# A change to a kernel

A Trainium2 kernel in raw Bass. Each change is traced through the code before it is run; then its result is given, and at the end why.

## The inputs

From the reference program:

~~~python
D_MODEL = 1024
BATCH = 1
SEQ = 256
DEPTH = 2
N_MIXERS = 2
NORM_EPS = 1e-6
GDN_K_HEADS = 8
GDN_V_HEADS = 16
GDN_HEAD_K = 128
GDN_HEAD_V = 128
GDN_CONV = 4
GDN_CHUNK = 64
GDN_QK = GDN_K_HEADS * GDN_HEAD_K
GDN_V = GDN_V_HEADS * GDN_HEAD_V
GDN_CONV_DIM = 2 * GDN_QK + GDN_V
GDN_PROJ = GDN_CONV_DIM + GDN_V + 2 * GDN_V_HEADS
SC_WIDTH = 2 * D_MODEL
SC_CONV = 3
SC_PROJ = 4 * SC_WIDTH
N_GDN_LAYERS = (DEPTH + 1) // 2
N_SC_LAYERS = DEPTH // 2
DEPTH_2 = 1
RET_HEADS = D_MODEL // 256
RET_QK_DIM = D_MODEL
RET_V_DIM = 2 * D_MODEL
RET_HEAD_QK = RET_QK_DIM // RET_HEADS
RET_HEAD_V = RET_V_DIM // RET_HEADS
RET_CHUNK = 128
ROPE_BASE = 10000.0
GN_EPS = 1e-5
CONV_DIM = D_MODEL
CONV_WIDTH = 31
LN_EPS = 1e-5
RMS_EPS = 1e-6
IN_SPLITS = (RET_QK_DIM, RET_QK_DIM, RET_V_DIM, RET_V_DIM, CONV_DIM, CONV_DIM, CONV_DIM, D_MODEL, D_MODEL)
IN_WIDTH = sum(IN_SPLITS)
_drawn_inputs = setup_inputs
def setup_inputs(seed=0):
    out = dict(first_inputs(seed))
    for name, value in second_inputs(seed + 1).items():
        if name != "x":
            out[name + "_2"] = value
    return out
def setup_inputs(seed=0):
    import zlib
    import numpy as np
    out = dict(_drawn_inputs(seed))
    spreads = {}
    factors = {'b_ada_2': 4.65,
     'pre_norm_g_2': 8.0,
     'conv_b_2': 23.637,
     'conv_ln_g_2': 8.0,
     'conv_ln_b_2': 42.948,
     'post_norm_g_2': 8.0}
    for name, (base, spread) in spreads.items():
        noise = np.random.default_rng([zlib.crc32(name.encode()), seed]).standard_normal(out[name].shape)
        drawn = base * np.exp(spread * noise) if base else spread * noise
        out[name] = __import__('jax').numpy.asarray(drawn.astype(out[name].dtype))
    for name, factor in factors.items():
        out[name] = (out[name] * factor).astype(out[name].dtype)
    return out
~~~

## The kernel

This version passes the check below. Parts that the changes do not touch are left out, as marked.

~~~python
import math
from contextlib import ExitStack
import numpy as np
import concourse.bass as bass
from concourse import mybir
F32 = mybir.dt.float32
F32R = mybir.dt.float32r
I32 = mybir.dt.int32
ACT = mybir.ActivationFunctionType
ALU = mybir.AluOpType
AX_X = mybir.AxisListType.X
P = 128
SEQ = 256
NT = SEQ // P
D = 1024
KT = D // P
KH2 = KT // 2
# ... lines 18 to 43 left out
CC = 256
# ... lines 45 to 51 left out
FIRST_BANK = {"conv_out": 2, "w_out": 2}
OUT_PIECES = 2
HANDED = [name for before, name in zip(ORDER, ORDER[1:]) if READ_BY[name] != READ_BY[before]]
FIRST = {}
# ... lines 56 to 62 left out
assert COUNT["sc_in"] == 4 * KT
# ... lines 64 to 69 left out
def build(nc, x_in, pre_norm_w, post_norm_w, gdn_w_in, gdn_conv_w, gdn_A_log, gdn_dt_bias, gdn_norm_w, gdn_w_out,
# ... lines 71 to 73 left out
    with ctx:
        def sem(name):
            return ctx.enter_context(nc.semaphore(name))
# ... lines 77 to 79 left out
        def at(name, offset, shape, dt=F32):
            return nc.alloc_sbuf_tensor_at(name, shape, dt, offset=offset)
# ... lines 82 to 89 left out
                n *= s
            return at(name, room(n), shape, dt)
        K = 1024
        o_raw = top[0]
        raw = [new(f"w_raw{s}", [P, KT, CC]) for s in range(RING)]
        w_hi = [new(f"w_hi{s}", [P, KH2, CC], F32R) for s in range(4)]
# ... lines 96 to 102 stand in the diff
        const = new("const", [P, C_LOW + 1, P])
        ident, ones = const[:, C_ID, :], const[:, C_ONE, :]
        o_row = room(4 * K)
        row = at("row", o_row, [P, D])
        nw_col = new("nw_col", [P, 1])
        par = new("par", [P, 4, P])
# ... lines 109 to 124 left out
        xn = at("xn", o_ar, [P, NT, D])
        hx = at("hx", o_ar + 8 * K, [P, KT, SEQ])
        junk = at("junk", o_ar + 8 * K, [P, NT, D])
        vecs = at("vecs", o_ada + 4 * K, [P, 4, P])
        qkvT = at("qkvT", o_ar, [P, 4 * KT, SEQ])
        zo = at("zo", o_ar + 32 * K, [P, NT, GV])
        PT = at("PT", o_ar + 48 * K, [P, NT, VH, P])
        cacc = [at(f"cacc{s}", o_yT + (24 + 2 * s) * K, [P, 2, SEQ]) for s in range(2)]
        sq = [at(f"sq{s}", o_yT + (28 + 2 * s) * K, [P, 2, SEQ]) for s in range(2)]
        ba_raw = at("ba_raw", o_ar + 32 * K, [P, KT, P])
        ba_hi = at("ba_hi", o_ar + 36 * K, [P, KT, P], F32R)
        ba_lo = at("ba_lo", o_ar + 40 * K, [P, KT, P], F32R)
        gz, gl, gs = (at(f"gate{s}", o_ar + (44 + s) * K, [P, SEQ]) for s in range(3))
# ... lines 138 to 143 left out
        S = [qkvT[:, 0:VH, 0:P], S1[:, :, :]]
# ... lines 145 to 151 left out
        kdec, R, U, V, s1 = (at(n, o_hT + 2 * s * K, [P, HG, P]) for s, n in enumerate(("kdec", "R", "U", "V", "s1")))
        qS = [at(f"qS{q}", o_hT + (10 + 2 * q) * K, [P, HG, P]) for q in range(2)]
        osq = [at("osq0", o_hT + 14 * K, [P, HG, P]), at("osq1", o_ada + 4 * K, [P, HG, P])]
        sc_u = at("sc_u", o_ar + 16 * K, [P, 2, SEQ])
        sc_cu = at("sc_cu", o_ar + 18 * K, [P, 2, SEQ])
        sc_v = at("sc_v", o_ar + 20 * K, [P, 2, SEQ])
# ... lines 158 to 163 stand in the diff
        qkT = at("qkT", o_q, [P, 2 * KT, SEQ])
        vt = at("vt", o_q + 16 * K, [P, NT, 2 * D])
        o_t = o_q + 32 * K
        st = at("st", o_t, [P, RH, 3 * P])
        glu, rp1, rp2 = (at(n, o_t + 2 * s * K, [P, 2, SEQ]) for s, n in enumerate(("glu", "rp1", "rp2")))
        lnm = at("lnm", o_t + 7 * K, [P, 2, SEQ])
        cT_hi, cT_lo = at("cT_hi", o_ar, [P, KT, SEQ], F32R), at("cT_lo", o_q + 24 * K, [P, KT, SEQ], F32R)
# ... lines 171 to 177 left out
        pos_i = at("pos_i", o_ar + 28 * K, [P, SEQ], I32)
        ang, turn = at("ang", o_ar + 29 * K, [P, SEQ]), at("turn", o_ar + 30 * K, [P, 2, SEQ])
        gdiag = at("gdiag", o_q, [P, KT, P])
        ln_sum = [at(f"ln_sum{s}", o_t + (9 + 2 * s) * K, [P, 2, SEQ]) for s in range(2)]
        psum = ctx.enter_context(nc.psum_tensor("psum", [P, 8, 512], F32))
        def bank(b, inner=SEQ):
            return psum[:, b, :].rearrange("p (a n) -> p a n", n=inner)
        raw_ready = [sem(f"raw_ready{s}") for s in range(RING)]
        hi_ready, lo_ready = sem("hi_ready"), sem("lo_ready")
        half_done = sem("half_done")
        bank_free = sem("bank_free")
# ... lines 189 to 191 left out
        vecs_loaded, small_loaded, ba_loaded, rope_loaded = (
            sem(n) for n in ("vecs_loaded", "small_loaded", "ba_loaded", "rope_loaded"))
# ... lines 194 to 226 left out
            sem(n) for n in ("w6_done", "z6_ready", "s6_done", "s6_ready"))
        kdec_ready, u_done, u_ready, o0_done, s1_done, s1_ready = (
            sem(n) for n in ("kdec_ready", "u_done", "u_ready", "o0_done", "s1_done", "s1_ready"))
        ks_done, r_ready, qs_ready, vn_done, vn_ready, o1_done = (
            sem(n) for n in ("ks_done", "r_ready", "qs_ready", "vn_done", "vn_ready", "o1_done"))
        oa_ready, ob_ready, osqa_ready, osqb_ready, o_var = (
# ... lines 233 to 240 stand in the diff
        rp_step = sem("rp_step")
        sco_done, st_ready, ro_done, gn_step, gn_ready = (
            sem(n) for n in ("sco_done", "st_ready", "ro_done", "gn_step", "gn_ready"))
        rg_ready = sem("rg_ready")
        ln_sum_step = sem("ln_sum_step")
# ... lines 246 to 277 left out
        def _(sp):
# ... lines 279 to 282 left out
            def chunk(g, slot, src, wait=True):
                if wait:
                    sp.wait_ge(lo_ready, g * 2 - 2 * (RING - 1))
                o = raw[slot][:, :, :] if src.shape[-1] == CC else wide(raw[slot])
                sp.dma_start(o, src).then_inc(raw_ready[slot], 16)
            def phase(name, where, with_ada=False, start=0, of=cols):
                g0 = FIRST[name]
# ... lines 290 to 411 left out
            for t in range(NT):
                for q in range(OUT_PIECES):
                    c = slice(q * D // OUT_PIECES, (q + 1) * D // OUT_PIECES)
# ... lines 415 to 419 left out
        def _(pe):
            def product(o, l_hi, l_lo, r_hi, r_lo, start, stop):
                pe.matmul(o, l_hi, r_hi, start=start, stop=False, skip_group_check=True)
                pe.matmul(o, l_hi, r_lo, start=False, stop=False, skip_group_check=True)
                return pe.matmul(o, l_lo, r_hi, start=False, stop=stop, skip_group_check=True)
            def chunk(i, g0, j, b, a_hi, a_lo, k0, channels, part, operand=None):
                o = bank(b)
                if part is None:
                    pe.wait_ge(bank_free, i * 4 + (g0 + j + 1))
                elif part == 0:
                    pe.wait_ge(bank_free, i * 4 + (g0 + j + 2))
                for h in range(2):
                    s = j % 2 * 2 + h
                    pe.wait_ge(lo_ready, i * 8 + (2 * (g0 + j) + h + 1))
                    for m in range(2):
                        mine = slice(m * P, (m + 1) * P)
                        for k in range(KH2):
                            ka = k0 + h * KH2 + k
                            if operand is not None and m == 0 and k % 2 == 0:
                                ready, before = operand
                                pe.wait_ge(ready, before + (h * KH2 + k) // 2 + 1)
                            first = m == 0 and h == 0 and k == 0 and part != 1
                            last = h == 1 and k == KH2 - 1 and part != 0
                            if channels:
                                mm = product(o[:, m, :], w_hi[s][:, k, mine], w_lo[s][:, k, mine], a_hi[:, ka, :], a_lo[:, ka, :], first, last)
# ... lines 445 to 450 stand in the diff
                    ka = k + 2 * h + e
                    mm = product(psum[:, b + m, :], a_hi[:, ka, mine], a_lo[:, ka, mine], wide(w_hi[s])[:, e, :], wide(w_lo[s])[:, e, :],
                                 start and h == 0 and e == 0, stop and h == 1 and e == 1)
                return mm
            def wide_half(g, h, b, a_hi, a_lo, k, start, stop, operand=None):
                if operand is not None:
                    pe.wait_ge(operand[0], operand[1] + k // 2 + h + 1)
                pe.wait_ge(lo_ready, 2 * g + h + 1)
                for m in range(NT):
                    mm = wide_piece(g, h, m, b, a_hi, a_lo, k, start, stop)
                mm.then_inc(half_done, 1)
            def wide_last(g, b, a_hi, a_lo, k, operand=None):
                for m in range(NT):
                    for h in range(2):
                        if m == 0:
                            if operand is not None:
                                pe.wait_ge(operand[0], operand[1] + k // 2 + h + 1)
                            pe.wait_ge(lo_ready, 2 * g + h + 1)
                        mm = wide_piece(g, h, m, b, a_hi, a_lo, k, False, True)
                        if m:
                            mm.then_inc(half_done, 1)
                        elif h:
                            mm.then_inc(first_done, 1)
            def wide_phase(name, a_hi, a_lo, operand=None, beside=None, upto=None):
                g0 = FIRST[name]
                for c in range(upto or COUNT[name]):
                    g = g0 + c
                    if c % 2 == 0:
                        pe.wait_ge(bank_free, g + 2)
                    if name == ORDER[-1] and c == COUNT[name] - 1:
                        wide_last(g, (FIRST_BANK[name] + c - 1) % 4, hT_hi, hT_lo, KH2)
                        return
                    b = 4 if name == "z" and c >= Z_AHEAD - 1 else (FIRST_BANK.get(name, 0) + c - c % 2) % 4
                    for h in range(2):
                        wide_half(g, h, b, a_hi, a_lo, c % 2 * KH2, c % 2 == 0, c % 2 == 1, operand if c < 2 else None)
                    if beside is not None:
                        beside(c)
            def wide_deep(name, a_hi, a_lo, operand, start=0):
                g0 = FIRST[name]
                for c in range(start, COUNT[name]):
                    if c % 4 == 0:
                        pe.wait_ge(bank_free, g0 + c // 2 + 2)
                    if c == COUNT[name] - 1:
                        wide_last(g0 + c, c // 4 * 2, a_hi, a_lo, c % 4 * KH2)
                        return
                    for h in range(2):
                        wide_half(g0 + c, h, c // 4 * 2, a_hi, a_lo, c % 4 * KH2, c % 4 == 0, c % 4 == 3, operand if c < 4 else None)
            def phase(name, a_hi, a_lo, channels, deep=False, operand=None, beside=None, loop_beside=None):
                g0 = FIRST[name]
                if name in HANDED and ORDER[ORDER.index(name) - 1] in DEEP:
                    pe.wait_ge(bank_free, 4 + g0)
                if deep:
# ... lines 503 to 509 stand in the diff
                        if beside is not None:
                            beside(4 * i + j)
                        if i_beside is not None:
                            loop_beside(i_beside, j)
                if beside is not None:
                    for i in range(COUNT[name] // 4):
                        step(i)
                elif loop_beside is not None:
# ... lines 518 to 527 left out
            def pre_norm(n, fill=(0, 0)):
                for t in range(NT):
                    keep_clock(fill[t])
                    for k in range(KT):
                        if k % KH2 == 0:
                            pe.wait_ge(xn_ready, (NT * n + t) * 2 + k // KH2 + 1)
# ... lines 534 to 538 left out
            pe.transpose(psum[:, 7, 0:2 * KT], vecs[0:2 * KT, 1, :], ident[0:2 * KT, 0:2 * KT]).then_inc(small_turned, 1)
            pe.wait_ge(taps_loaded, 16)
            pe.transpose(psum[:, 3, 0:P], vecs[:, 0, :], ident).then_inc(small_turned, 1)
            pre_norm(0)
            def squares(n):
                pe.wait_ge(sq_ready, n + 1)
                for m in range(2):
                    for t in range(NT):
                        col = n // 4 * (NT * KH) + t * KH + 2 * (n % 4) + m
                        mm = pe.matmul(psum[:, 7, col:col + 1], sq[n % 2][:, m, t * P:(t + 1) * P], ones[:, 0:1], start=True, stop=True)
# ... lines 549 to 573 left out
            def beside_qkv(c):
# ... lines 575 to 600 left out
                if c == 10:
                    pe.wait_ge(nb_ready, 1)
                    pe.wait_ge(e_ready, 4)
                    pe.transpose(psum[0:NT * VH, 6, 0:P], nb[:, :, :].rearrange("p t n -> p (t n)"), ident).then_inc(small_turned, 1)
# ... lines 605 to 631 left out
            def level5_w(n):
                p, c = GROUPS[n]
                if n == 0:
                    pe.wait_ge(bank_free, 4 + FIRST["z"] + Z_AHEAD - 1)
# ... lines 636 to 677 left out
            def apply(p, stage):
# ... lines 679 to 683 left out
                if stage == 1:
# ... lines 685 to 688 left out
                    if p == 1:
                        pe.wait_ge(bank_free, 4 + FIRST["gdn_out"])
# ... lines 691 to 726 left out
            for r in range(ROUNDS):
                if r < 8:
                    level5_w(r)
                if r < 4:
                    g, h, m = FIRST["z"] + Z_AHEAD, r // 2, r % 2
                    pe.wait_ge(lo_ready, 2 * g + h + 1)
                    mm = wide_piece(g, h, m, 4, hT_hi, hT_lo, KH2, False, True)
                    if m:
                        mm.then_inc(half_done, 1)
# ... lines 736 to 830 left out
        def _(act):
# ... lines 832 to 842 left out
            def chunks(name, each=None, unroll=False, ahead=0, held=0, upto=None):
                g0 = FIRST[name]
# ... lines 845 to 896 left out
            def y_norm(n, name):
                mid, last = COUNT[name] // 2 - 1, COUNT[name] - 1
                b0 = FIRST_BANK.get(name, 0)
                def each(i, j, done):
                    c = 4 * i + j
                    if c == mid:
                        y_square(n, b0, 0, 0)
                        y_square(n, b0, 0, 1).then_inc(bank_free, COUNT[name] // 2)
                    if c == last:
# ... lines 906 to 912 left out
                        y_square(n, b, 1, 1).then_inc(bank_free, COUNT[name] // 2)
                        act.wait_ge(bank_free, 4 + FIRST[name] + COUNT[name])
# ... lines 915 to 942 left out
            def silu(c):
                act.wait_ge(bank_free, 4 + c + 1)
                act.activation(qkvT[:, 2 * QKV[c]:2 * QKV[c] + 2, :], cacc[c % 2][:, :, :], ACT.Silu).then_inc(qkv_ready, 1)
# ... lines 946 to 952 left out
            for c in range(COUNT["qkv"]):
                split_hi(0, 0, c + 1, 1)
                if c == 6:
                    act.wait_ge(l2_sum, KT // 2)
                    act.activation(lnss[:, :, :].rearrange("p t n -> p (t n)"), psum[:, 7, 0:NT * KH], ACT.Ln, bias=eps_r[:, :]).then_inc(lnss_ready, 1)
# ... lines 958 to 960 left out
                if c == 11:
                    act.wait_ge(small_turned, 4)
                    act.activation(nbT[:, :], psum[0:NT * VH, 6, 0:P], ACT.Copy).then_inc(nbT_ready, 1)
                act.wait_ge(half_done, 2 * c + 6)
# ... lines 965 to 970 left out
                if c == 1:
                    act.wait_ge(ba_loaded, 32)
                    act.activation(ba_hi[:, :, :], ba_raw[:, :, :], ACT.Copy).then_inc(ba_hi_ready, 1)
# ... lines 974 to 977 left out
                if c == 3:
# ... lines 979 to 981 left out
                    act.activation(bg[0:VH, :], psum[0:VH, 6, 0:SEQ], ACT.Sigmoid).then_inc(beta_ready, 1)
# ... lines 983 to 990 left out
            def beside_z(i, j, done):
# ... lines 992 to 994 left out
                if j % 2:
                    act.wait_ge(half_done, done)
                    act.activation(zo[:, :, c // 2 * CW2:(c // 2 + 1) * CW2], psum[:, j - 1:j + 1, :], ACT.Silu).then_inc(bank_free, 2)
# ... lines 998 to 1005 left out
                if c == 0:
                    for n in range(2):
                        act.wait_ge(k_turned, n + 1)
                        act.activation(ktok[:, HG * n:HG * (n + 1), :], bank(5 + n, P), ACT.Copy).then_inc(ktok_ready, 1)
# ... lines 1010 to 1019 left out
            def level6(n):
                p, c = GROUPS[n]
                act.wait_ge(s6_done, n + 1)
                act.activation(S[c][0:2 * BS, HG * p:HG * (p + 1), 2 * BS:P], bank(3, 2 * BS)[0:2 * BS, 0:HG, :], ACT.Copy).then_inc(s6_ready, 1)
            def apply(p, stage):
                b0, b1 = (bank(b - 2 * (p % 2), P) for b in (6, 7))
                if stage == 1:
                    act.wait_ge(u_done, p + 1)
                    act.activation(U[:, :, :], b0, ACT.Copy).then_inc(u_ready, 1)
                if stage == 2:
# ... lines 1030 to 1034 left out
                    act.activation(s1[:, :, :], b0, ACT.Copy).then_inc(s1_ready, 1)
                if stage == 3:
# ... lines 1037 to 1039 left out
                    for a in range(HG):
                        h = HG * p + a
                        i = act.activation(qS[p % 2][:, a, :], b1[:, a, :], ACT.Copy, scale=eg[:, 1, h:h + 1])
                    i.then_inc(qs_ready, 1)
                if stage == 4:
                    act.wait_ge(vn_done, p + 1)
                    act.activation(V[:, :, :], b0, ACT.Copy).then_inc(vn_ready, 1)
# ... lines 1047 to 1051 left out
                if stage == 6:
                    hs = slice(HG * p, HG * (p + 1))
                    act.wait_ge(o_var, p + 1)
                    act.activation(o_rs[:, :, hs], o_ss[:, :, hs], ACT.Sqrt).then_inc(o_std, 1)
            def turn_y(q):
                for kp in (2 * q, 2 * q + 1):
                    act.wait_ge(yT_turned, kp + 1)
                    act.activation(yT_hi[:, 2 * kp:2 * kp + 2, :], bank(2 + kp % 2), ACT.Copy, scale=nw_col[:, :]).then_inc(yhi_ready, 1)
            for r in range(ROUNDS):
                if r == 4:
                    act.wait_ge(half_done, 4 + 2 * FIRST["gdn_out"])
                    act.activation(zo[:, :, 3 * CW2:4 * CW2], psum[:, 4:6, :], ACT.Silu).then_inc(bank_free, 2)
# ... lines 1064 to 1072 left out
                    level6(r - 3)
                for at_r, j, h in OUT_SPLITS:
                    if r == at_r:
                        split_hi(FIRST["gdn_out"], 0, j, h)
            chunks("gdn_out", y_norm(0, "gdn_out"), unroll=True, ahead=2, held=1)
            pre_norm(1, lambda k: gain1[:, KT + k:KT + k + 1])
# ... lines 1079 to 1097 stand in the diff
            def beside_sc_out(i, j, done):
                halves(i, j, done)
                if i == 1 and j == 0:
                    act.wait_ge(ang_ready, 1)
                    act.activation(trig[:, :, :], turn[:, :, :], ACT.Sin).then_inc(trig_ready, 1)
                    act.activation(warm[:, 0:1], eps_r[:, :], ACT.Sqrt)
# ... lines 1104 to 1106 left out
            def glu_each(i, j, done):
                if j % 2 == 0:
                    act.wait_ge(half_done, done)
# ... lines 1110 to 1112 left out
            def tokens_out(dst, func):
                def each(i, j, done):
                    if j % 2:
                        act.wait_ge(half_done, done)
                        act.activation(dst[:, :, bass.ds(i * 1024 + j // 2 * CW2, CW2)], psum[:, j - 1:j + 1, :], func).then_inc(bank_free, 2)
                return each
            def channels_out(dst, func):
                def each(i, j, done):
                    act.wait_ge(half_done, done)
                    act.activation(dst[:, bass.ds(i * 8 + 2 * j, 2), :], bank(j), func).then_inc(bank_free, 1)
                return each
            chunks("v", tokens_out(vt, ACT.Copy))
            z_ret = tokens_out(zr, ACT.Silu)
            def group_norm(h):
# ... lines 1127 to 1131 left out
                for t in range(NT):
# ... lines 1133 to 1135 left out
                    act.activation(og[t][:, :], psum[:, 4 + n % 4, :], ACT.Identity, scale=grs[:, t:t + 1], bias=gnm[:, t:t + 1]).then_inc(gn_ready, 1)
# ... lines 1137 to 1148 left out
            def split_two(q):
                for kp in (2 * q, 2 * q + 1):
# ... lines 1151 to 1153 left out
                    act.activation(yT_hi[:, 2 * kp:2 * kp + 2, :], bank(4 + kp % 4), ACT.Copy).then_inc(yhi_ready, 1)
# ... lines 1155 to 1157 left out
            def layer_norm(i, j, done):
# ... lines 1159 to 1164 left out
                if c == 3:
                    act.wait_ge(var_done, 1)
                    act.activation(lnm[:, 1, :], psum[:, 7, 0:SEQ], ACT.Sqrt, scale=1.0 / D, bias=eps_n[:, :]).then_inc(ln_step, 1)
# ... lines 1168 to 1172 left out
                if c == 5:
                    for q in range(KT // 2):
                        pair = slice(2 * q, 2 * q + 2)
                        act.wait_ge(lnz_ready, q + 1)
                        act.activation(cT_hi[:, pair, :], cv[:, pair, :], ACT.Copy).then_inc(chi_ready, 1)
            chunks("ret_out", layer_norm, unroll=True)
            act.activation(warm[:, 1:2], eps_r[:, :], ACT.Sqrt)
            def merged(i, j, done):
                act.wait_ge(mg_ready, j + 1)
                act.activation(hT_hi[:, 2 * j:2 * j + 2, :], rp2[:, :, :], ACT.Copy).then_inc(mhi_ready, 1)
# ... lines 1183 to 1185 left out
        def _(pool):
# ... lines 1187 to 1190 left out
            pool.tensor_scalar(keep[:, :], const[:, C_LOW, :], -1.0, 1.0, ALU.mult, ALU.add).then_inc(filled, 1)
# ... lines 1192 to 1194 left out
            for n in range(NT * NPAIR):
                p, c = n // NT, n % NT
                mine = PT[:, c, HG * p:HG * (p + 1), :]
                pool.wait_ge(pt_ready, n + 1)
                pool.tensor_tensor(mine, mine, heads(keep[:, :], HG), ALU.mult).then_inc(masked, 1)
# ... lines 1200 to 1204 left out
            pool.wait_ge(lo_ready, 2 * (FIRST["z"] + 7))
# ... lines 1206 to 1208 left out
            for p in range(NPAIR):
                if p == 0:
                    pool.wait_ge(half_done, 4 + 2 * FIRST["gdn_out"])
# ... lines 1212 to 1226 left out
            pool.tensor_tensor(ln_sum[0][:, :, :], cv[:, 0:2, :], cv[:, 2:4, :], ALU.add).then_inc(ln_sum_step, 1)
            pool.wait_ge(ln_sum_step, 1)
            pool.wait_ge(cv_step, CW * 6)
            pool.tensor_tensor(ln_sum[0][:, :, :], ln_sum[0][:, :, :], cv[:, 4:6, :], ALU.add).then_inc(ln_sum_step, 1)
            pool.wait_ge(a2_ready, 2)
            pool.tensor_tensor(ln_sum[1][:, :, :], a2[:, 0:2, :], a2[:, 2:4, :], ALU.add).then_inc(ln_sum_step, 1)
            pool.wait_ge(ln_sum_step, 3)
            pool.wait_ge(a2_ready, 3)
            pool.tensor_tensor(ln_sum[1][:, :, :], ln_sum[1][:, :, :], a2[:, 4:6, :], ALU.add).then_inc(ln_sum_step, 1)
        @block.vector
        def _(dve):
            def part_lo(o, whole, hi):
                return dve.tensor_tensor(o, whole, hi.bitcast(F32), ALU.subtract)
            def split_lo(g0, i, j, h):
# ... lines 1241 to 1243 left out
                dve.wait_ge(hi_ready, i * 8 + (2 * (g0 + j) + h + 1))
                part_lo(w_lo[s][:, :, :], raw[j % RING][:, h * KH2:(h + 1) * KH2, :], w_hi[s][:, :, :]).then_inc(lo_ready, 1)
            def chunks(name, each=None, unroll=False, before_last=None, ahead=0, held=0, upto=None):
                g0 = FIRST[name]
                def step(i):
                    for j in range(4 if upto is None else min(4, upto - 4 * i)):
# ... lines 1250 to 1253 left out
                        if j == 0 and name in HANDED and READ_BY[name] == "dve":
                            dve.wait_ge(bank_free, 4 + g0)
# ... lines 1256 to 1266 left out
            def normed(n, t):
                steps = (NT * n + t) * 2
                dve.wait_ge(pre_ss, steps + 1)
                dve.tensor_scalar(part[:, t:t + 1], ss[:, 2 * t:2 * t + 1], RMS_EPS, None, ALU.add).then_inc(pre_rstd, 1)
# ... lines 1271 to 1301 left out
            def y_piece(n, b, block, t):
                columns = slice(block * CW2, (block + 1) * CW2)
                dve.wait_ge(row_loaded, 16 * (n + 1))
                dve.tensor_tensor(xn[:, t, columns], psum[:, b + t, :], row[:, columns], ALU.mult).then_inc(y_ready, 1)
            def x_next(n, t):
# ... lines 1307 to 1309 left out
                for q in range(OUT_PIECES):
                    c = slice(q * D // OUT_PIECES, (q + 1) * D // OUT_PIECES)
                    dve.scalar_tensor_tensor(out=x[:, t, c], in0=xn[:, t, c], scalar=rstd[:, 2 + t:3 + t], in1=x[:, t, c],
                                             op0=ALU.mult, op1=ALU.add).then_inc(x_ready, 1)
            def y_norm(n, name, between=None):
                mid, last = COUNT[name] // 2 - 1, COUNT[name] - 1
                b0, g0 = FIRST_BANK.get(name, 0), FIRST[name]
                def each(i, j, done):
                    c = 4 * i + j
                    if c == mid:
                        dve.wait_ge(half_done, done)
# ... lines 1321 to 1325 left out
                    if c == last:
# ... lines 1327 to 1330 left out
                        dve.wait_ge(half_done, done)
# ... lines 1332 to 1345 left out
            dve.memset(gain2[:, 0:1], 0.0).then_inc(bank_free, 4)
            dve.memset(gain2[:, 1:2], 0.0).then_inc(half_done, 4)
            dve.wait_ge(small_turned, 1)
            dve.tensor_copy(gain1[:, :], psum[:, 7, 0:2 * KT]).then_inc(small_ready, 1)
            dve.wait_ge(small_ready, 1)
            def between():
                dve.wait_ge(small_turned, 2)
                dve.tensor_copy(par[:, 0, :], psum[:, 3, 0:P]).then_inc(small_ready, 1)
# ... lines 1354 to 1358 left out
            def taps(c):
                dve.wait_ge(tap0, c + 1)
                n = 0
                for tap in range(GCONV - 2, -1, -1):
                    s = GCONV - 1 - tap
                    for m in range(2):
# ... lines 1365 to 1373 left out
                        else:
                            a.then_inc(bank_free, 1)
# ... lines 1376 to 1387 left out
            for c in range(COUNT["qkv"]):
                if c == 6:
# ... lines 1390 to 1399 left out
                    dve.tensor_tensor(wdec[:, :], psum[:, 6, SEQ:SEQ + VH], ngk[:, 0, :], ALU.add).then_inc(wd_sub, 1)
# ... lines 1401 to 1405 left out
                if c == 3:
                    dve.wait_ge(small_loaded, SMALL)
                    dve.wait_ge(ba_done, 1)
                    dve.tensor_scalar(gz[gr, :], psum[gr, 6, 0:SEQ], acols[gr, 1:2], None, ALU.add).then_inc(gate_v, 1)
                    dve.wait_ge(gate_v, 1)
                    dve.scalar_tensor_tensor(out=gl[gr, :], in0=gz[gr, :], scalar=-1.0, in1=gz[gr, :], op0=ALU.mult, op1=ALU.max).then_inc(gate_v, 1)
                if c == 4:
                    dve.wait_ge(gate_a, 3)
                    dve.scalar_tensor_tensor(out=gs[gr, :], in0=gz[gr, :], scalar=0.0, in1=gs[gr, :], op0=ALU.max, op1=ALU.add).then_inc(gate_v, 1)
# ... lines 1415 to 1417 left out
                    for t in range(NT):
                        cs = slice(t * P, (t + 1) * P)
                        dve.tensor_tensor_scan(bg[gr, cs], const[gr, C_ONE, :], gz[gr, cs], 0.0, ALU.mult, ALU.add).then_inc(g_ready, 1)
                    dve.wait_ge(small_turned, 3)
                    dve.tensor_copy(par[:, 1:4, :].rearrange("p a n -> p (a n)")[:, 0:376], psum[:, 5, 0:376]).then_inc(small_ready, 1)
# ... lines 1423 to 1433 left out
            def solve_op(j, second):
# ... lines 1435 to 1437 left out
                mine = outer[:, 0:n * m].rearrange("p (r c) -> p r c", c=m)
                dve.wait_ge(solve_step, 2 * j + 1 + second)
                if not second:
                    col = L3[:, j, j + 1:BS].rearrange("p (r c) -> p r c", c=1).to_broadcast([P, n, m])
                    row_j = T3[:, j:j + 1, 0:m].to_broadcast([P, n, m])
                    dve.tensor_tensor(mine, col, row_j, ALU.mult).then_inc(solve_step, 1)
                else:
                    dve.tensor_tensor(T3[:, j + 1:BS, 0:m], T3[:, j + 1:BS, 0:m], mine, ALU.add).then_inc(solve_step, 1)
# ... lines 1446 to 1451 left out
            def beside_z(i, j, done):
# ... lines 1453 to 1465 left out
                if c == 5:
                    dve.wait_ge(l2_sum, KT)
                    dve.tensor_scalar(epsq[:, :, :].rearrange("p t n -> p (t n)"), psum[:, 7, NT * KH:2 * NT * KH], RMS_EPS, RMS_EPS * HD,
                                      ALU.add, ALU.mult).then_inc(epsq_ready, 1)
# ... lines 1470 to 1493 left out
            def apply(p, stage):
# ... lines 1495 to 1506 left out
                if stage == 5:
                    dve.wait_ge(o1_done, p + 1)
                    dve.tensor_tensor(qS[p % 2][:, :, :], b1, qS[p % 2][:, :, :], ALU.add).then_inc(o1_ready, 1)
                if stage == 6:
# ... lines 1511 to 1513 left out
                    for t in range(NT):
                        both = over(epsq[:, t, 2 * p:2 * p + 2], P, 2)
                        ss4 = twos(o_ss[:, t, hs])
                        i = dve.scalar_tensor_tensor(out=ss4, in0=ss4, scalar=1.0 / HD, in1=both, op0=ALU.mult, op1=ALU.add)
# ... lines 1518 to 1525 left out
            def turn_y(q):
                for kp in (2 * q, 2 * q + 1):
                    pair = slice(2 * kp, 2 * kp + 2)
# ... lines 1529 to 1544 left out
                        split_lo(FIRST["gdn_out"], 0, j, h)
            chunks("gdn_out", y_norm(0, "gdn_out"), unroll=True, ahead=2, held=1)
            pre_norm(1, lambda k: gain1[:, KT + k:KT + k + 1])
            split_lo(FIRST["sc_in"], 0, 1, 0)
            def ada_rows(i, s):
                dve.wait_ge(ada_ready[s], i * 16 + 16)
# ... lines 1551 to 1589 stand in the diff
                dve.wait_ge(mod_done, 1)
                dve.tensor_tensor(mod[:, 0:2 * KT], psum[:, 0, 0:2 * KT], par[:, 1, V_BADA:V_BADA + 2 * KT], ALU.add).then_inc(mod_ready, 1)
                dve.wait_ge(mod_ready, 1)
                dve.scalar_tensor_tensor(out=gain2[:, :], in0=mod[:, KT:2 * KT], scalar=1.0, in1=par[:, 1, V_PRE2:V_PRE2 + KT],
                                         op0=ALU.add, op1=ALU.mult).then_inc(gain2_ready, 1)
                dve.wait_ge(gain2_ready, 1)
            def angles():
# ... lines 1597 to 1610 left out
                angle(dve.tensor_scalar(cos_t, ang[:, :], 1.0 / (2 * pi), magic, ALU.mult, ALU.add))
                angle(dve.tensor_scalar(cos_t, cos_t, magic, None, ALU.subtract))
                for c in (c1, c2, c3):
                    angle(dve.scalar_tensor_tensor(out=ang[:, :], in0=cos_t, scalar=-c, in1=ang[:, :], op0=ALU.mult, op1=ALU.add))
                lim = float(np.nextafter(np.float32(pi), np.float32(0)))
                angle(dve.tensor_scalar(sin_t, ang[:, :], lim, -lim, ALU.min, ALU.max))
                angle(dve.tensor_scalar(ang[:, :], ang[:, :], pi / 2, None, ALU.add))
                angle(dve.tensor_scalar(cos_t, ang[:, :], pi, -2 * pi, ALU.is_gt, ALU.mult))
                angle(dve.tensor_tensor(cos_t, cos_t, ang[:, :], ALU.add))
# ... lines 1620 to 1629 left out
            dve.tensor_tensor(mod[:, gates], psum[:, 2, gates], par[:, 1, V_BADA + 2 * KT:V_BADA + 3 * KT], ALU.add).then_inc(mod_ready, 1)
# ... lines 1631 to 1633 left out
            def conv_op(pair, tap, e):
# ... lines 1635 to 1637 left out
                if tap == 0 and e == 0:
                    dve.wait_ge(bank_free, 4 + FIRST["glu"] + 2 * pair + 2)
                if tap == 0:
                    dve.tensor_scalar(cv[:, n, :], src, w, col(V_CB, n), ALU.mult, ALU.add).then_inc(cv_step, 1)
                else:
                    dve.wait_ge(cv_step, step - 1)
                    dve.scalar_tensor_tensor(out=cv[:, n, :], in0=src, scalar=w, in1=cv[:, n, :], op0=ALU.mult, op1=ALU.add).then_inc(cv_step, 1)
# ... lines 1645 to 1648 left out
            def glu_each(i, j, done):
                c = 4 * i + j
                if j % 2:
                    dve.wait_ge(half_done, done)
                    dve.wait_ge(glu_ready, i * 2 + (j // 2 + 1))
                    dve.tensor_tensor(aP[:, bass.ds(i * 4 + j // 2 * 2, 2), CPAD:CPAD + SEQ], bank(j), (glu, rp1)[j // 2][:, :, :],
                                      ALU.mult).then_inc(bank_free, 2)
# ... lines 1656 to 1662 left out
                if c == 6:
                    dve.wait_ge(gate_row, 1)
                    dve.wait_ge(row_loaded, 16 * 3)
                    for s in range(2):
                        half = slice(512 * s, 512 * (s + 1))
                        dve.tensor_tensor(row[:, half], row[:, half], psum[:, 4 + s, :], ALU.mult).then_inc(row_mul, 1)
# ... lines 1669 to 1671 left out
            def rotate(i, j, done):
                c = 4 * i + j
                conv_share(3)
                dve.wait_ge(half_done, done)
                dve.tensor_tensor(rp1[:, :, :], bank(j), cos2, ALU.mult)
                dve.tensor_tensor(rp2[:, :, :], bank(j), sin2, ALU.mult).then_inc(bank_free, 1)
                dve.wait_ge(bank_free, 4 + FIRST["qk"] + c + 1)
                dve.tensor_tensor(qkT[:, 2 * c:2 * c + 1, :], rp1[:, 0:1, :], rp2[:, 1:2, :], ALU.subtract)
                dve.tensor_tensor(qkT[:, 2 * c + 1:2 * c + 2, :], rp2[:, 0:1, :], rp1[:, 1:2, :], ALU.add).then_inc(rp_step, 1)
                dve.wait_ge(rp_step, c + 1)
            dve.wait_ge(bank_free, 4 + FIRST["qk"])
            chunks("qk", rotate, unroll=True)
            def decayed(i, j, done):
                c = 4 * i + j
                conv_share(9 if c < RH else 8)
                if c < RH:
                    dve.wait_ge(sco_done, c + 1)
                    dve.tensor_tensor(st[:, c, :], psum[:, 4 + c, 0:3 * P], decay[:, c, :], ALU.mult).then_inc(st_ready, 1)
            dve.wait_ge(decay_loaded, 16)
            dve.wait_ge(bank_free, 4 + FIRST["v"])
# ... lines 1692 to 1697 left out
            def group_norm(i, j, done):
# ... lines 1699 to 1704 left out
                dve.bn_stats(gst[:, t, :], psum[:, 4 + n % 4, :]).then_inc(gn_step, 1)
# ... lines 1706 to 1727 left out
            def layer_norm(i, j, done):
# ... lines 1729 to 1731 left out
                if c == 1:
                    dve.wait_ge(mean_done, 1)
                    dve.tensor_scalar(lnm[:, 0, :], psum[:, 6, 0:SEQ], 1.0 / D, None, ALU.mult).then_inc(ln_mean, 1)
# ... lines 1735 to 1748 left out
                if j % 2:
                    dve.wait_ge(half_done, done)
                    b = 2 * i + j // 2
                    o = gab[:, 2 * b:2 * b + 2, :]
                    dve.tensor_tensor(o, bank(j // 2), o, ALU.mult).then_inc(bank_free, 2)
# ... lines 1754 to 1758 left out
            def merged(i, j, done):
# ... lines 1760 to 1762 left out
                dve.wait_ge(half_done, done)
                dve.tensor_tensor(rp2[:, :, :], bank((FIRST_BANK["conv_out"] + j) % 4), gab[:, KT + 2 * j:KT + 2 * j + 2, :], ALU.mult).then_inc(bank_free, 1)
                dve.wait_ge(bank_free, 4 + FIRST["conv_out"] + j + 1)
                dve.tensor_tensor(rp2[:, :, :], rp2[:, :, :], gab[:, pair, :], ALU.add).then_inc(mg_ready, 1)
                dve.wait_ge(mg_ready, j + 1)
                dve.wait_ge(mhi_ready, j + 1)
                part_lo(hT_lo[:, pair, :], rp2[:, :, :], hT_hi[:, pair, :]).then_inc(mop_ready, 1)
# ... lines 1770 to 1818 left out
~~~

## The check

Each version is built for the chip and then run in the instruction-level simulator with its race detector on. The run must end, and the outputs must be finite and agree with the reference within bounds. A version can fail by a data race, a semaphore race, a deadlock, NaN or inf, wrong values, a read of memory that it has not written, or a refusal by the build. The simulator fills memory that was never written with NaN and refuses most reads of bytes that still belong to an earlier tile.

## Change 1, to the kernel above

~~~diff
--- before.py
+++ after.py
@@ -96,7 +96,8 @@
         w_lo = [new(f"w_lo{s}", [P, KH2, CC], F32R) for s in range(4)]
         x = new("x", [P, NT, D])
         o_hT, o_yT, o_ada, o_ar = room(16 * K), room(32 * K), room(8 * K), room(64 * K)
-        hT_hi, hT_lo = at("hT_hi", o_hT, [P, KT, SEQ], F32R), at("hT_lo", o_hT + 8 * K, [P, KT, SEQ], F32R)
+        hT = at("hT", o_hT, [P, 2, KT, SEQ], F32R)
+        hT_hi, hT_lo = hT[:, 0, :, :], hT[:, 1, :, :]
         yT_hi, yT_lo = at("yT_hi", o_yT, [P, 2 * KT, SEQ], F32R), at("yT_lo", o_yT + 16 * K, [P, 2 * KT, SEQ], F32R)
         ada = [at(f"ada{s}", o_ar + (44 + 4 * s) * K, [P, D]) for s in range(ADA)]
         ada_sum = at("ada_sum", o_ar + 32 * K, [P, ADA, D])
@@ -158,6 +159,9 @@
         sc_y = at("sc_y", o_ar + 22 * K, [P, 2, SEQ])
         sc_z = at("sc_z", o_ar + 24 * K, [P, 2, SEQ])
         sc_yz = at("sc_yz", o_ar + 26 * K, [P, 2, SEQ])
+        sc_cb = at("sc_cb", o_ar + 28 * K, [P, 2, SEQ])
+        sc_zs = at("sc_zs", o_ar + 30 * K, [P, 2, SEQ])
+        sc_part = at("sc_part", o_ar, [P, 2, 2, SEQ])
         aP = at("aP", o_ar, [P, KT, CPAD + SEQ])
         cv = at("cv", o_ar + 9728, [P, KT, SEQ])
         o_q = o_ar + 9728 + 8 * K
@@ -233,8 +237,7 @@
             sem(n) for n in ("oa_ready", "ob_ready", "osqa_ready", "osqb_ready", "o_var"))
         o_rstd, og_ready = sem("o_rstd"), sem("og_ready")
         yT_turned, yhi_ready, y_op_ready = sem("yT_turned"), sem("yhi_ready"), sem("y_op_ready")
-        sc_u_ready, sc_v0, sc_step, sc_z_ready = (
-            sem(n) for n in ("sc_u_ready", "sc_v0", "sc_step", "sc_z_ready"))
+        sc_cu_ready, sc_act, sc_step = sem("sc_cu_ready"), sem("sc_act"), sem("sc_step")
         mod_done, mod_ready, gain2_ready = sem("mod_done"), sem("mod_ready"), sem("gain2_ready")
         glu_ready, ang_step, ang_ready, trig_ready = (
             sem(n) for n in ("glu_ready", "ang_step", "ang_ready", "trig_ready"))
@@ -445,6 +448,20 @@
                             else:
                                 mm = product(o[:, m, :], a_hi[:, ka, mine], a_lo[:, ka, mine], w_hi[s][:, k, :], w_lo[s][:, k, :], first, last)
                     mm.then_inc(half_done, 1)
+            def chunk_apart(i, g0, j, operand=None):
+                pe.wait_ge(bank_free, i * 4 + (g0 + j + 1))
+                for h in range(2):
+                    s = j % 2 * 2 + h
+                    pe.wait_ge(lo_ready, i * 8 + (2 * (g0 + j) + h + 1))
+                    for m in range(2):
+                        o, mine = psum[:, 2 * j + m, :], slice(m * P, (m + 1) * P)
+                        for k in range(KH2):
+                            ka = h * KH2 + k
+                            if operand is not None and m == 0 and k % 2 == 0:
+                                pe.wait_ge(operand[0], operand[1] + ka // 2 + 1)
+                            pe.matmul(o, w_hi[s][:, k, mine], hT[:, :, ka, :], start=ka == 0, stop=False, skip_group_check=True)
+                            mm = pe.matmul(o[:, 0:SEQ], w_lo[s][:, k, mine], hT_hi[:, ka, :], start=False, stop=ka == KT - 1, skip_group_check=True)
+                    mm.then_inc(half_done, 1)
             def wide_piece(g, h, m, b, a_hi, a_lo, k, start, stop):
                 s, mine = g % 2 * 2 + h, slice(m * P, (m + 1) * P)
                 for e in range(2):
@@ -503,7 +520,9 @@
                     pe.wait_ge(*operand)
                 def step(i, i_beside=None):
                     for j in range(4):
-                        if deep:
+                        if name == "sc_in":
+                            chunk_apart(i, g0, j, operand if j == 0 else None)
+                        elif deep:
                             chunk(i, g0, j, j // 2, a_hi, a_lo, j % 2 * KT, channels, j % 2, operand if j == 1 else None)
                         else:
                             chunk(i, g0, j, (FIRST_BANK.get(name, 0) + j) % 4, a_hi, a_lo, 0, channels, None, operand if j == 0 else None)
@@ -1079,19 +1098,19 @@
             split_hi(FIRST["sc_in"], 0, 1, 0)
             def sc_each(i, j, done):
                 g = FIRST["sc_in"]
-                if j == 0:
-                    act.wait_ge(half_done, done)
-                    act.activation(sc_u[:, :, :], bank(0), ACT.Copy).then_inc(sc_u_ready, 1)
                 if j == 2:
-                    act.wait_ge(bank_free, i * 4 + (4 + g + 2))
+                    act.wait_ge(sc_cu_ready, i + 1)
                     for m in range(2):
                         w = par[:, 1, bass.ds(i * 2 + (V_SC + (SCONV - 1) * 16 + m), 1)]
                         a = act.activation(sc_v[:, m, :], sc_cu[:, m, :], ACT.Copy, scale=w)
-                    a.then_inc(sc_v0, 1)
+                    a.then_inc(sc_act, 1)
+                act.wait_ge(half_done, done)
+                act.wait_ge(bank_free, i * 4 + (4 + g + j - 1))
+                act.activation(sc_part[:, j % 2, :, :], psum[:, 2 * j:2 * j + 2, SEQ:2 * SEQ], ACT.Copy).then_inc(sc_act, 1)
                 if j == 3:
-                    act.wait_ge(half_done, done)
-                    act.activation(sc_z[:, :, :], bank(3), ACT.Silu).then_inc(sc_z_ready, 1)
                     act.wait_ge(bank_free, i * 4 + (4 + g + 4))
+                    act.activation(sc_z[:, :, :], sc_zs[:, :, :], ACT.Silu).then_inc(sc_act, 1)
+                    act.wait_ge(sc_step, i * 6 + 6)
                     act.activation(yT_hi[:, bass.ds(i * 2, 2), :], sc_yz[:, :, :], ACT.Copy).then_inc(yhi_ready, 1)
             chunks("sc_in", sc_each)
             halves = y_norm(1, "sc_out")
@@ -1551,39 +1570,46 @@
                 dve.wait_ge(ada_used, i * ADA + (s + 1))
                 dve.scalar_tensor_tensor(out=ada_sum[:, s, :], in0=ada[s][:, :], scalar=par[:, 1, bass.ds(i + V_C, 1)], in1=ada_sum[:, s, :],
                                          op0=ALU.mult, op1=ALU.add).then_inc(ada_used, 1)
+            def sc_whole(o, i, j, done):
+                dve.wait_ge(half_done, done)
+                dve.wait_ge(sc_act, i * 6 + (1, 2, 4, 5)[j])
+                dve.tensor_tensor(o[:, :, :], psum[:, 2 * j:2 * j + 2, 0:SEQ], sc_part[:, j % 2, :, :], ALU.add).then_inc(bank_free, 1)
             def sc_each(i, j, done):
                 g = FIRST["sc_in"]
                 if j == 0:
                     ada_rows(i, 0)
+                    sc_whole(sc_u, i, 0, done)
                 if j == 1:
                     ada_rows(i, 1)
-                    dve.wait_ge(half_done, done)
-                    dve.wait_ge(sc_u_ready, i + 1)
-                    dve.tensor_tensor(sc_cu[:, :, :], bank(1), sc_u[:, :, :], ALU.mult).then_inc(bank_free, 2)
+                    sc_whole(sc_cb, i, 1, done)
+                    dve.wait_ge(bank_free, i * 4 + (4 + g + 2))
+                    dve.tensor_tensor(sc_cu[:, :, :], sc_cb[:, :, :], sc_u[:, :, :], ALU.mult).then_inc(sc_cu_ready, 1)
                 if j == 2:
-                    dve.wait_ge(sc_v0, i + 1)
+                    dve.wait_ge(sc_act, i * 6 + 3)
                     n = 0
                     for tap in range(SCONV - 2, -1, -1):
                         s = SCONV - 1 - tap
                         for m in range(2):
                             if n >= 2:
-                                dve.wait_ge(sc_step, i * 4 + (n - 1))
+                                dve.wait_ge(sc_step, i * 6 + (n - 1))
                             o = sc_v[:, m, s:SEQ]
                             dve.scalar_tensor_tensor(out=o, in0=sc_cu[:, m, 0:SEQ - s],
                                                      scalar=par[:, 1, bass.ds(i * 2 + (V_SC + tap * 16 + m), 1)],
                                                      in1=o, op0=ALU.mult, op1=ALU.add).then_inc(sc_step, 1)
                             n += 1
-                    dve.wait_ge(half_done, done)
-                    dve.wait_ge(sc_step, i * 4 + 4)
-                    dve.tensor_tensor(sc_y[:, :, :], bank(2), sc_v[:, :, :], ALU.mult).then_inc(bank_free, 1)
+                    sc_whole(sc_cb, i, 2, done)
+                    dve.wait_ge(bank_free, i * 4 + (4 + g + 3))
+                    dve.wait_ge(sc_step, i * 6 + 4)
+                    dve.tensor_tensor(sc_y[:, :, :], sc_cb[:, :, :], sc_v[:, :, :], ALU.mult).then_inc(sc_step, 1)
                 if j == 3:
-                    dve.wait_ge(sc_z_ready, i + 1)
-                    dve.wait_ge(bank_free, i * 4 + (4 + g + 3))
-                    dve.tensor_tensor(sc_yz[:, :, :], sc_y[:, :, :], sc_z[:, :, :], ALU.mult).then_inc(bank_free, 1)
+                    sc_whole(sc_zs, i, 3, done)
+                    ada_rows(i, 2)
+                    dve.wait_ge(sc_act, i * 6 + 6)
+                    dve.wait_ge(sc_step, i * 6 + 5)
+                    dve.tensor_tensor(sc_yz[:, :, :], sc_y[:, :, :], sc_z[:, :, :], ALU.mult).then_inc(sc_step, 1)
                     dve.wait_ge(yhi_ready, i + (KT + 1))
                     pair = bass.ds(i * 2, 2)
                     part_lo(yT_lo[:, pair, :], sc_yz[:, :, :], yT_hi[:, pair, :]).then_inc(y_op_ready, 1)
-                    ada_rows(i, 2)
             dve.wait_ge(small_ready, 3)
             chunks("sc_in", sc_each)
             def shift_scale_gate():
~~~

### Trace

1. Hunks in order.
- `hT` becomes one [P, 2, KT, SEQ] F32R tensor at `o_hT`; `hT_hi` and `hT_lo` are views of it.
- New SBUF: `sc_cb` at o_ar+28K, `sc_zs` at +30K, `sc_part` at o_ar+0.
- Semaphores: `sc_u_ready`, `sc_v0`, `sc_z_ready` go; `sc_cu_ready`, `sc_act` arrive; `sc_step` becomes 6 per trip.
- PE: `chunk_apart` uses banks 2j and 2j+1; `phase` picks it for `sc_in`.
- ScalarE `sc_each`: copies the upper half of each bank pair to `sc_part`; silu reads `sc_zs`.
- VectorE: `sc_whole` adds the halves; the multiplies read SBUF.

2. Views. The tensor holds 2*8*256*4 = 16 KiB per partition, the size of `o_hT`. The hi view takes bytes 0 to 8K and the lo view 8K to 16K, as before. Uses such as `hT_hi[:, 2 * j:2 * j + 2, :]` slice a view the way `ident` is already sliced from `const`. Same bytes, same dtype.

3. Matmul shapes. `hT[:, :, ka, :]` is [P, 2, 256], 512 moving columns, into `psum[:, 2 * j + m, :]`, 512 fp32, one whole bank. The Trainium skill allows at most 512 columns and one bank. Moving order is hi then lo, so columns 0:256 receive w_hi*hi and 256:512 receive w_hi*lo. The second matmul adds w_lo*hi to `o[:, 0:SEQ]`. The same three products are therefore formed. The output is written as one free dimension and the input as two; the element counts agree, and no printed rule asks for equal ranks.

4. Does one `start` clear another group's bits? The skill says a first matmul clears its whole bank. Each m now has its own bank, and `start=ka == 0` is true only at h=0, k=0. That matmul covers all 512 columns, so the next w_lo matmul finds its bits set and adds. Bank 2j+1 is started separately. No partial sum is lost.

5. Bank reuse. Chunk 4i+j waits `bank_free >= 4i + g0 + j + 1`. With the initial 4, that value means chunk 4i+j-4 is freed, the last user of banks 2j, 2j+1 within the phase. At i=0, banks 4 to 7 belonged to earlier work. Chunk 0 already waits `operand[1] + ka // 2 + 1`, reaching `operand[1] + 4` at ka=6; if this is the count of `hT_lo` pairs, all `pre_norm` transposes have been read. The body of `pre_norm` is left out. After `sc_in`, `sc_out`'s bank use follows releases of all of a chunk's reads, because `sc_whole` waits for ScalarE first. The mod matmuls are unseen.

6. Totals of `bank_free`. Formerly 2 at j=1, 1 at j=2, 1 at j=3. Now one per j, 4 per trip, so phase ends agree. All increments in the phase remain on VectorE, as before, so no second engine can meet a wait early.

7. `sc_act` per trip: part0 1, part1 2, taps copy 3, part2 4, part3 5, silu 6. `sc_whole` waits `(1, 2, 4, 5)[j]`; the taps wait 3; `sc_yz` waits 6. For i=0 these are 1, 2, 4, 5; for i=3, 19, 20, 22, 23; for i=7, 43, 44, 46, 47. They match.

8. `sc_part` slot reuse. ScalarE at j waits `4i + 4 + g + j - 1`, meaning chunk 4i+j-2 was summed. At i=0, j=0 that is 3+g, already passed; at i=1, j=0 it is 7+g, the release of i=0, j=2. That chunk is the last reader of slot 0. Closed.

9. Deadlock? ScalarE at j=2 waits `sc_cu_ready` i+1, given by VectorE at j=1, which needs `sc_act` 2, issued earlier. At j=3 ScalarE issues part3 (5), then waits `bank_free` 4+g+4, given by `sc_whole` j=3 after 5. Silu gives 6, VectorE gives `sc_step` 6, ScalarE writes `yT_hi`, and VectorE takes `yhi_ready`. `ada_rows(i, 2)` has moved before these waits and depends on its loads and its own chain. Waiting for `half_done` at each j matches `channels_out`, which does so under the same `chunks`.

10. Same-engine reads on VectorE. The skill warns that a following instruction may read stale data.
- `sc_cu` reads `sc_cb` and `sc_u` after `4 + g + 2`, both sums complete.
- `sc_y` waits 3 for `sc_cb` and `sc_step` 4 for the taps.
- `sc_yz` waits `sc_step` 5 and `sc_act` 6.
- ScalarE's `yT_hi` waits 6.

Rewrites: `sc_cb` at j=2 follows `sc_act` 4, which follows `sc_cu_ready`. `sc_v` and `sc_z` of trip i+1 follow ScalarE's wait for `sc_step` 6 of trip i. `sc_zs` of trip i+1 follows the silu. Each is ordered.

11. PSUM conflicts. ScalarE reads 2j, 2j+1; VectorE reads the same banks only after the matching `sc_act`; PE is on other banks. VectorE has one PSUM input and one SBUF input in each sum, which is legal.

12. `sc_part` over `xn` (o_ar, 8K). Its first write follows `half_done` of chunk 0, hence the transposes that read `xn`. `y_piece` of `sc_out` writes `xn` on VectorE after its last `sc_whole`. `hx` and `junk` start at 8K, outside its 4K.

13. `sc_cb` (28K to 30K) and `sc_zs` (30K to 32K) share bytes with `pos_i` (28K, 1K), `ang` (29K, 1K) and `turn` (30K, 2K). `ang` and `turn` are written by VectorE in `angles`, defined after `sc_in` and awaited in `beside_sc_out` at i=1, so after the last `sc_zs` read. The question is who fills `pos_i`, and when: the old layout placed it just past `sc_yz`, so an early fill was harmless then. The filling line and its wait are left out, so this stays an open risk without a printed failing order. The older tenant, `qkvT` groups 28 to 31, belongs to the finished mixer that `sc_in`'s operand depends on.

14. Weighing. Every printed count, bank and read chain agrees. The riskiest new access is `sc_cb` over `pos_i`, where only an unseen fill could race. For the PSUM sums, `dve.wait_ge(sc_act, i * 6 + (1, 2, 4, 5)[j])` closes the order. The forecast is a pass, with a data race on the `pos_i` bytes as the main alternative.

Verdict before the run: it passes the check (chance of passing: 60 in 100).

### Result

The version failed with a data race.

~~~text
RaceCondition: Single-core race (core 0)
WRITE(sc_cb_149) without proper synchronization with prior op WRITE(pos_i_171) that updates rope_loaded to 16, but this WRITE only waited on rope_loaded >= 0. The prior op is SDMA packets on HWDGE queue of SP (qSPDynamicHW) engines 0,1,2,3,4,5,6,7,8,9,10,11,12,13,14,15 (#143 on engine 0).
Prior Instruction I-416 :  SP DMACopy out=[dt.int32@pos_i_171_set:[[256, 128], [1, 256]]] in=[dt.int32@in_positions_2_dram_set:[[0, 128], [1, 256]]] queue=qSPDynamicHW mode=Copy oob_is_err=True cce_op=AluOpType.bypass single_packet=False ant_dge_precooked=True  update:S[rope_loaded]+=16
Current Instruction I-7897 : DVE TensorTensor wait:S[sc_act]>=R[DVE_tmp_7894] out=[dt.float32@sc_cb_149_set:[[512, 128], [1, 512]]] in=[dt.float32@psum_set+1024:[[4096, 128], [512, 2], [1, 256]], dt.float32@sc_part_151_set+512:[[1024, 128], [1, 512]]] op=AluOpType.add  update:S[bank_free]++1
~~~

## Trying a fix

Step 13 left this open: current instruction I-7897, `sc_whole` at j=1, writes `sc_cb` over `pos_i`, whose SP fill I-416 raises `rope_loaded` to 16, never awaited there. Waiting cannot save the positions; `sc_cb` needs other bytes: `xn`'s idle second half, beside `sc_part`.

~~~diff
--- before.py
+++ after.py
@@ -160,5 +160,5 @@
         sc_z = at("sc_z", o_ar + 24 * K, [P, 2, SEQ])
         sc_yz = at("sc_yz", o_ar + 26 * K, [P, 2, SEQ])
-        sc_cb = at("sc_cb", o_ar + 28 * K, [P, 2, SEQ])
+        sc_cb = at("sc_cb", o_ar + 4 * K, [P, 2, SEQ])
         sc_zs = at("sc_zs", o_ar + 30 * K, [P, 2, SEQ])
         sc_part = at("sc_part", o_ar, [P, 2, 2, SEQ])
~~~

`sc_cb` now takes 4K to 6K, past `sc_part` (0 to 4K) and below `hx` (8K). Its first write waits for `half_done` after the transposes of `xn`; `y_piece` rewrites `xn` only after the last `sc_y`. No count changes. Remaining risks are an unseen tenant of those bytes, an unseen early write under `sc_zs`, and PSUM use around `sc_in` that the first race hid. A pass is likelier. Chance of passing: 77 in 100.

The patched version passed the check.

The run confirms that moving `sc_cb` off `pos_i` ends the race, and that no second fault was hidden behind it in the simulator; the patched version was not run on a chip. The patch cures the fault: it adds no wait and gives up nothing. `sc_zs` still shares bytes with `turn`. That `y_piece` comes after the last `sc_y` rests partly on left-out lines, so it is likely.

## Why change 1 failed

The rule that decides the case is the one that the message applies: a write over bytes that a DMA has filled must be ordered after that DMA's completion. The waits printed in `sc_whole`, on `half_done` and on `sc_act`, concern other work. Before the change the scratch buffers ended with `sc_yz` at 28K, exactly where `pos_i` begins.

A chip would be harmed (not run). If the load lands first, as is likely since the message names it as the prior operation, the positions are gone before `angles` uses them; if it lands late, it corrupts the scratch values. The Trainium skill's DMA page states that only the full semaphore increment shows that the data has landed.

The trace in hindsight. Step 13 found the pair and asked the right question, then left it as "an open risk without a printed failing order", and step 14 forecast a pass. The printed code showed no wait that orders the pair: `rope_loaded` is declared with the load semaphores `vecs_loaded`, `small_loaded` and `ba_loaded`, and neither `sc_whole` nor VectorE's `sc_each` waits on it. A fill issued early is lost to `sc_cb`; a fill issued after `sc_in` would need a wait that covers `sc_cb`'s last reader, and the diff adds none in SP code.

Step 13's remark that an early fill was harmless in the old layout was right and pointed to failure. Its reading of `turn` under `sc_zs` agrees with the run of the patched version, which keeps that overlap.

Step 8's "already passed" cites 3+g without its ground; VectorE's `dve.memset(gain2[:, 0:1], 0.0).then_inc(bank_free, 4)` and the preceding phases' counts give 4+g.

To carry over. When a change puts a new scratch buffer on hand-placed SBUF offsets, list every other name on those bytes, including DMA targets filled for a later phase, and require an order for each. Either the other use is over before the new buffer's first write, which for a load means that its data has landed and has been read for the last time, or it begins only after the new buffer's last use. The order may come from a direct wait or through a chain of waits.
